# A change to a kernel

A Trainium2 kernel in raw Bass. Each change is traced through the code before it is run; then its result is given, and at the end why.

## The inputs

From the reference program:

~~~python
D_MODEL = 2048
BATCH = 1
SEQ = 512
DEPTH = 1
N_META = 16
CHUNK = 64
N_HEADS_A = 8
HEAD_DIM_K = 128
HEAD_DIM_V = 128
QK_DIM = N_HEADS_A * HEAD_DIM_K
V_DIM = N_HEADS_A * HEAD_DIM_V
CONV_K = 4
POOL_WINDOWS = (2, 4, 8, 16)
N_POOL_GROUPS = 4
POOL_GROUP_DIM = 256
POOL_DIM = N_POOL_GROUPS * POOL_GROUP_DIM
FFN_DIM = -(-(8 * D_MODEL) // (3 * 256)) * 256
RMS_EPS = 1e-6
L2_EPS = 1e-6
IN_SIZES = (QK_DIM, QK_DIM, V_DIM, V_DIM, N_HEADS_A, N_HEADS_A, POOL_DIM, D_MODEL, D_MODEL)
IN_DIM = QK_DIM * 2 + V_DIM * 2 + N_HEADS_A * 2 + POOL_DIM + D_MODEL * 2
kernel_name = 'hybrid_gated_deltanet_multiscale_pool_block'
_drawn_inputs = setup_inputs
def setup_inputs(seed: int = 0) -> dict:
    key = jax.random.key(seed)
    ks = jax.random.split(key, 20)
    f32 = jnp.float32
    nrm = lambda k, shape, scale: jax.random.normal(k, shape, f32) * scale
    gain = lambda k, shape: 1.0 + 0.02 * jax.random.normal(k, shape, f32)
    dt_init = jnp.exp(jax.random.uniform(ks[5], (DEPTH, N_HEADS_A), f32, np.log(1e-3), np.log(1e-1)))
    return {
        'x': nrm(ks[0], (BATCH, SEQ, D_MODEL), 1.0),
        'meta_tokens': nrm(ks[1], (N_META, D_MODEL), 1.0),
        'norm_mix_w': gain(ks[2], (DEPTH, D_MODEL)),
        'w_in': nrm(ks[3], (DEPTH, D_MODEL, IN_DIM), D_MODEL ** -0.5),
        'conv_w': nrm(ks[4], (DEPTH, CONV_K, 2 * QK_DIM + V_DIM), CONV_K ** -0.5),
        'a_log': jnp.log(jax.random.uniform(ks[6], (DEPTH, N_HEADS_A), f32, 1.0, 16.0)),
        'dt_bias': dt_init + jnp.log(-jnp.expm1(-dt_init)),
        'o_norm_w': gain(ks[7], (DEPTH, HEAD_DIM_V)),
        'w_proj_a': nrm(ks[8], (DEPTH, V_DIM, D_MODEL), V_DIM ** -0.5),
        'pool_w': nrm(ks[9], (DEPTH, N_POOL_GROUPS, POOL_GROUP_DIM, POOL_GROUP_DIM), POOL_GROUP_DIM ** -0.5),
        'pool_scale': gain(ks[10], (DEPTH, POOL_DIM)),
        'w_proj_b': nrm(ks[11], (DEPTH, POOL_DIM, D_MODEL), POOL_DIM ** -0.5),
        'w_out': nrm(ks[12], (DEPTH, D_MODEL, D_MODEL), D_MODEL ** -0.5),
        'norm_ffn_w': gain(ks[13], (DEPTH, D_MODEL)),
        'w_ffn_gate': nrm(ks[14], (DEPTH, D_MODEL, FFN_DIM), D_MODEL ** -0.5),
        'w_ffn_up': nrm(ks[15], (DEPTH, D_MODEL, FFN_DIM), D_MODEL ** -0.5),
        'w_ffn_down': nrm(ks[16], (DEPTH, FFN_DIM, D_MODEL), FFN_DIM ** -0.5),
        'norm_final_w': gain(ks[17], (D_MODEL,)),
    }
def setup_inputs(seed=0):
    import zlib
    import numpy as np
    out = dict(_drawn_inputs(seed))
    spreads = {}
    factors = {'norm_mix_w': 3.821,
     'o_norm_w': 27.66,
     'pool_scale': 22.708,
     'norm_ffn_w': 14.935,
     'norm_final_w': 7.997}
    for name, (base, spread) in spreads.items():
        noise = np.random.default_rng([zlib.crc32(name.encode()), seed]).standard_normal(out[name].shape)
        drawn = base * np.exp(spread * noise) if base else spread * noise
        out[name] = __import__('jax').numpy.asarray(drawn.astype(out[name].dtype))
    for name, factor in factors.items():
        out[name] = (out[name] * factor).astype(out[name].dtype)
    return out
~~~

## The kernel

This version passes the check below. Parts that the changes do not touch are left out, as marked.

~~~python
from contextlib import ExitStack
import numpy as np
import concourse.bass as bass
from concourse import mybir
from concourse.alu_op_type import AluOpType as ALU
F32 = mybir.dt.float32
F32R = mybir.dt.float32r
ACT = mybir.ActivationFunctionType
AX = mybir.AxisListType
P = 128
META = 16
SEQ = 512
TOK = META + SEQ
HALF = TOK // 2
D = 2048
KT = D // P
HEADS = 8
QT, K_T, VT = 0, HEADS, 2 * HEADS
CONV = 4
POOL_GROUPS = 4
FFN = 5632
# ... lines 22 to 27 stand in the diff
COL_GATES = COL_P + POOL_GROUPS * 2 * P
SLOTS = 4
CHUNK = 1024
# ... lines 31 to 36 stand in the diff
N_MERGE = D // UNIT
N_OUT = D // BLOCK
N_FFN = FFN // BLOCK
TT = SEQ // P
CH = SEQ // P
# ... lines 42 to 48 stand in the diff
FREE = dict(a_copied=2, conv_done=2, qkv_ready=2, gate_freed=2, gates_stored=16, o_stored=1, p_copied=2,
            z_silu=2, z_y=2, z_lo=2, ya_gated=2, yb_gated=2, merged_sum=2, h1_ready=TT, h2_ready=TT,
            silu_ready=2, act_y=2, act_lo=2)
G_A = 0
# ... lines 53 to 60 left out
rows_landed ab_landed small_landed poolw_landed scalew_landed
consts_built rows_turned vectors_ready vectors_more
x_squared x_rms_a x_rms x_diag x_turned x_weighted x_hi x_lo x_lo_v
# ... lines 64 to 70 stand in the diff
beta_k_ready vb_ready kd_factor kd_ready
kk_done kq_done nt_ready pt_ready level_masked s_products rhs_ready qs_ready
# ... lines 73 to 84 left out
def hybrid_block(nc, x, meta_tokens, norm_mix_w, w_in, conv_w, a_log, dt_bias, o_norm_w, w_proj_a, pool_w,
                 pool_scale, w_proj_b, w_out, norm_ffn_w, w_ffn_gate, w_ffn_up, w_ffn_down, norm_final_w, out):
    ctx = ExitStack()
    with ctx:
        S = {n: ctx.enter_context(nc.semaphore(n)) for n in SEMAPHORES}
# ... lines 90 to 93 left out
        def place(name, shape, dtype=F32, at=None):
            size = int(np.prod(shape[1:])) * 4
            offset = top[0] if at is None else at
            if at is None:
                top[0] += (size + 63) // 64 * 64
            return nc.alloc_sbuf_tensor_at(name, shape, dtype, offset=offset)
# ... lines 100 to 102 left out
        ident = place("ident", [P, P])
# ... lines 104 to 107 left out
        levels = place("levels", [P, LEVELS, P])
        minus_half = place("minus_half", [P, 16])
        zero = minus_half[:, 12:16]
        vec_a = place("vec_a", [P, CONV * 3 * HEADS])
# ... lines 112 to 114 left out
        g_all = place("g_all", [P, CH + 1, HEADS])
        b_all = place("b_all", [P, CH + 1, HEADS])
# ... lines 117 to 119 left out
        small = place("small", [P, 160])
        state_at = top[0]
        state = place("state", [P, HEADS, P])
        hn_at = top[0]
        hn_hi = place("hn_hi", [P, KT, TOK], F32R)
        hn_lo = place("hn_lo", [P, KT, TOK], F32R)
        qkv_at = top[0]
        qkv = place("qkv", [P, 3 * HEADS, TOK])
        kv_at = qkv_at + HEADS * TOK * 4
        v_at = kv_at + HEADS * TOK * 4
        tmp_at = top[0]
        B = [place(f"gdn{i}", [P, GH, P]) for i in range(14)]
        top[0] = tmp_at + 16 * SEQ * 4
        ext_at = top[0]
# ... lines 134 to 137 left out
        x_junk = place("x_junk", [P, D], at=qkv_at + (TT + 1) * D * 4)
        rows_a = place("rows_a", [CONV * 3 * HEADS, P], at=qkv_at + (TT + 2) * D * 4)
# ... lines 140 to 161 stand in the diff
        pooled = place("pooled", [P, HEADS, SEQ], at=v_at)
        zt = place("zt", [P, 2, SEQ], at=ext_at)
        zy = place("zy", [P, 2, SEQ], at=ext_at + 4096)
# ... lines 165 to 186 left out
        PS = ctx.enter_context(nc.psum_tensor("psum", [P, 8, 512], F32))
        def bank(i, heads=GH):
            return PS[:, i, :].rearrange("p (h c) -> p h c", h=4)[:, 0:heads, :]
        def last_bank(t, b):
            return PS[:, (4 if b == 0 else 0) + t, :]
        def zb_bank(i):
# ... lines 193 to 198 stand in the diff
            return g_static % SLOTS
        gcur, bcur = (small[:, 0:8], small[:, 130:138]), (small[:, 8:16], small[:, 138:146])
        norm_s, norm_e, norm_r = small[:, 16:24], small[:, 24:32], small[:, 32:40]
        sums = small[:, 40:56]
        egc, egl, ged, nbeg = small[:, 56:60], small[:, 60:64], small[:, 64:68], small[:, 68:72]
# ... lines 204 to 215 stand in the diff
        def blocks_of(b, l, odd):
# ... lines 217 to 219 left out
        w_in_v = w_in[0].rearrange("(k p) n -> p k n", p=P)
# ... lines 221 to 235 left out
        def _(sp):
            def load_x(u, src, rows):
                sp.dma_start(xt[u][0:rows, :], src).then_inc(x_landed[u], 16)
            def load(g, g_static, src, k):
                if not (isinstance(g, int) and g < SLOTS):
                    sp.wait_ge(S["lo_ready"], g - (SLOTS - 1))
                s = slot(g_static)
                sp.dma_start(raw[s][:].rearrange("p (k n) -> p k n", k=k), src).then_inc(landed[s], 16)
# ... lines 244 to 247 left out
            sp.dma_start(rows_a[:, :], conv_w[0].rearrange("j (m p) -> (j m) p", p=P)).then_inc(S["rows_landed"], 16)
            at = 0
            for v, n in ((norm_mix_w[0], KT), (norm_ffn_w[0], KT), (pool_scale[0], HEADS), (o_norm_w[0], 1)):
                sp.dma_start(rows_b[at:at + n, :], v.rearrange("(m p) -> m p", p=P)).then_inc(S["rows_landed"], 16)
                at += n
# ... lines 253 to 266 stand in the diff
            with sp.Fori(0, N_POOL) as u:
                for c in range(4):
                    load(G_P + 4 * u + c, c, w_in_v[:, 4 * c:4 * c + 4, bass.ds(COL_P + UNIT * u, UNIT)], 4)
# ... lines 270 to 272 left out
            sp.wait_ge(S["gates_stored"], FREE["gates_stored"] + 16 * N_GATES)
# ... lines 274 to 326 left out
        def _(pool):
            built = [0]
            def const(ins):
                built[0] += 1
                ins.then_inc(S["consts_built"], 1)
                pool.wait_ge(S["consts_built"], built[0])
# ... lines 333 to 375 left out
            for dst, src, w in ((meta_upper[:], upper[:], META), (meta_block[:], ones[:], META),
                                (meta_sel[:], ones[:, 0:HEADS], 1)):
                dv, sv = (a.rearrange("p (n w) -> p n w", w=w) for a in (dst, src))
                const(pool.affine_select(out=dv, in_=sv, compare_op=ALU.is_ge, fill=0.0, base=0,
# ... lines 380 to 405 stand in the diff
                    pool.tensor_copy(B[b][:], qkv[:, t0 + h0:t0 + h0 + GH, tok]).then_inc(S["staged"], 1)
                pool.tensor_copy(gcur[hf], g_all[:, row, :].rearrange("p o h -> p (o h)")).then_inc(S["staged"], 1)
                pool.tensor_copy(bcur[hf], b_all[:, row, :].rearrange("p o h -> p (o h)")).then_inc(S["staged"], 1)
            def gdn_pool(n, hf, following):
# ... lines 410 to 419 left out
                for l in range(LEVELS):
# ... lines 421 to 424 left out
                    if l >= 1:
                        if l >= 2:
                            pool.wait_ge(S["tt_product"], LEVELS * v + l - 1)
                        dead = blocks_of(XB[l % 2][:], l, 1)
                        if l == 2:
                            pool.wait_ge(S["t_ready"], (LEVELS - 1) * v + 1)
                        nothing = zero.unsqueeze(2).unsqueeze(3).broadcast_to(dead.shape)
                        pool.tensor_tensor(dead, nothing, nothing, ALU.mult).then_inc(S["x_cleared"], 1)
                    if l == 3 and following is not None:
# ... lines 434 to 441 stand in the diff
            gdn_pool(CH - 1, 0, (CH - 1, 1))
            gdn_pool(CH - 1, 1, None)
            pool.wait_ge(S["state_ready"], 2 * CH + 1)
# ... lines 445 to 449 left out
            for i in range(HEADS):
# ... lines 451 to 453 left out
                for l in range(g + 1):
                    s = 1 << l
                    dst = win[l % 2]
# ... lines 457 to 478 left out
        def _(act):
# ... lines 480 to 503 left out
            act.activation(vec_a[:], PS[:, 0, 0:CONV * 3 * HEADS], ACT.Copy).then_inc(S["vectors_ready"], 1)
            act.activation(vec_b[:], PS[:, 1, 0:2 * KT + HEADS + 1], ACT.Copy).then_inc(S["vectors_ready"], 1)
            for u in range(TT + 1):
                if 2 <= u + 1 <= TT:
                    square_tile(u + 1)
                hi_quads(u, xy, x_tokens(u), META if u == 0 else P)
# ... lines 510 to 517 stand in the diff
                            act.wait_ge(S["conv_done"], FREE["conv_done"] + 2 * u + m - 1)
                            act.activation(conv_in[m][:, CONV - 1:CONV - 1 + TOK].rearrange("p (a b) -> p a b", a=2),
                                           PS[:, 2 * m:2 * m + 2, 0:HALF], ACT.Copy).then_inc(S["a_copied"], 1)
# ... lines 521 to 530 stand in the diff
            act.activation(alog_b[:], alog_b[:], ACT.Exp).then_inc(S["ab_act"], 1)
            act.wait_ge(S["ab_vec"], 2)
# ... lines 533 to 549 stand in the diff
                act.wait_ge(S["qkv_turned"], 3 * v + 1)
                act.activation(B[12][:], bank(0), ACT.Square).then_inc(S["q_squared"], 1)
                act.wait_ge(S["qkv_turned"], 3 * v + 2)
                act.activation(B[13][:], bank(1), ACT.Square).then_inc(S["k_squared"], 1)
# ... lines 554 to 690 left out
            for n, (count, t, part, width) in enumerate(pieces):
# ... lines 692 to 694 left out
                first = 0 if part == 0 else D // 2 + BLOCK * (part - 1)
# ... lines 696 to 698 left out
        def _(dve):
# ... lines 700 to 725 left out
            for u in range(TT + 1):
                if 2 <= u + 1 <= TT:
                    diagonal(u + 1)
                weight_quads(u, xy, nmix, x_tokens(u), META if u == 0 else P)
# ... lines 730 to 745 stand in the diff
                                else:
                                    dve.wait_ge(S["conv_step"], 3 * r + j)
                                    ins = dve.scalar_tensor_tensor(conv_acc[m][:], src, tap, conv_acc[m][:],
# ... lines 749 to 760 stand in the diff
            bc5 = [P, CH + 1, HEADS]
            dve.tensor_tensor(ab_t[0][:], lg[:, :, HEADS:], dtb_b[:].unsqueeze(1).broadcast_to(bc5), ALU.add) \
                .then_inc(S["ab_vec"], 1)
            dve.wait_ge(S["ab_vec"], 1)
            dve.scalar_tensor_tensor(ab_t[1][:], ab_t[0][:], -1.0, ab_t[0][:], ALU.mult, ALU.min) \
                .then_inc(S["ab_vec"], 1)
            dve.wait_ge(S["ab_act"], 4)
            dve.scalar_tensor_tensor(ab_t[3][:], ab_t[0][:], 0.0, ab_t[2][:], ALU.max, ALU.add).then_inc(S["ab_vec"], 1)
# ... lines 769 to 818 stand in the diff
                bh = bcur[hf][:, h0:h0 + GH]
                dve.wait_ge(S["q_squared"], v + 1)
                dve.tensor_reduce(norm_s[:, 0:GH], B[12][:], AX.X, ALU.add).then_inc(S["norms_a"], 1)
                dve.wait_ge(S["k_squared"], v + 1)
                dve.tensor_reduce(norm_s[:, GH:], B[13][:], AX.X, ALU.add).then_inc(S["norms_a"], 1)
# ... lines 824 to 898 left out
                for b in range(GH):
                    ins = dve.scalar_tensor_tensor(state[:, h0 + b, :], state[:, h0 + b, :], egl[:, b:b + 1],
# ... lines 901 to 1010 left out
            def down(g, u, blocks=N_OUT):
                for blk in range(blocks):
                    for c in range(2):
                        if c == 1:
                            for t in range(TT):
# ... lines 1016 to 1018 left out
                                dst = h[:, t, BLOCK * blk:BLOCK * (blk + 1)]
# ... lines 1020 to 1030 left out
            for t in range(TT):
                for b in range(2):
                    dve.wait_ge(S["down_done"], (TT - 1) * (N_OUT * N_FFN - 2) + 2 * t + b + 1)
                    dve.wait_ge(S["h2_ready"], FREE["h2_ready"] + TT * (N_OUT * N_FFN - 2))
                    dst = h[:, t, BLOCK * (2 + b):BLOCK * (3 + b)]
# ... lines 1036 to 1048 left out
        def _(pe):
# ... lines 1050 to 1057 left out
                                        diag[u % (TT + 1)][0:rows, 0:rows], start=True, stop=True)
                    ins.then_inc(S["x_turned"], 1)
# ... lines 1060 to 1068 stand in the diff
                        for m in range(2):
                            for k in range(4):
                                kt = 4 * c + k
                                hi, lo = halves(kt)
                                w = [t[c][:].rearrange("p (k n) -> p k n", k=4)[:, k, P * m:P * (m + 1)]
                                     for t in (whi, wlo)]
                                for j, (lhs, mv) in enumerate(((w[0], hi[i]), (w[0], lo[i]), (w[1], hi[i]))):
                                    ins = pe.matmul(outs(m)[i], lhs, mv, start=kt == 0 and j == 0,
                                                    stop=kt == KT - 1 and j == 2)
                            if i == 1 and m == 0 and c == 3:
                                ins.then_inc(S[done], 1)
                        if i == 1:
                            ins.then_inc(S["chunk_used"], 1)
            def chunk_products(g, g_static, j, n_chunks, moving, outs, done, freed, used=True):
                s = slot(g_static)
                pe.wait_ge(S["lo_ready"], g + 1)
                for m in range(2):
                    if j == 0:
                        freed(m)
                    for k in range(4):
                        kt = 4 * j + k
                        hi, lo = moving(kt)
                        w = [t[s][:].rearrange("p (k n) -> p k n", k=4)[:, k, P * m:P * (m + 1)] for t in (whi, wlo)]
                        for i, (lhs, mv) in enumerate(((w[0], hi), (w[0], lo), (w[1], hi))):
                            for o, r in zip(outs(m), mv):
                                ins = pe.matmul(o, lhs, r, start=kt == 0 and i == 0,
                                                stop=kt == 4 * n_chunks - 1 and i == 2)
                            end = k == 3 and i == 2
                            if end and m == 0 and j == n_chunks - 1:
                                ins.then_inc(S[done], 1)
                            if end and m == 1:
                                ins.then_inc(S["chunk_used"], 1)
                            yield
            def run(products):
                for _ in products:
                    pass
            def token_chunk(g, g_static, k0, n_k, lhs_of, banks, done, freed):
                s = slot(g_static)
                pe.wait_ge(S["lo_ready"], g + 1)
                for t in range(TT):
                    if k0 == 0:
                        freed(t)
                    for k in range(2):
                        hi, lo = lhs_of(k0 + k, t)
                        w = [b[s][:, BLOCK * k:BLOCK * (k + 1)] for b in (whi, wlo)]
                        first, last = k0 + k == 0, k0 + k == n_k - 1
# ... lines 1115 to 1129 left out
            def hn_halves(kt):
                return tuple([b[:, kt, HALF * i:HALF * (i + 1)] for i in range(2)] for b in (hn_hi, hn_lo))
            def hn_real(kt):
# ... lines 1133 to 1187 stand in the diff
                pe.wait_ge(S["staged"], 5 * v + 5)
                pe.wait_ge(S["state_ready"], v + 1)
                for j, b in enumerate((7, 8, 6)):
                    if j == 2:
                        pe.wait_ge(S["o_stored"], FREE["o_stored"] + v)
                    for i in range(GH):
# ... lines 1194 to 1397 left out
~~~

## The check

Each version is built for the chip and then run in the instruction-level simulator with its race detector on. The run must end, and the outputs must be finite and agree with the reference within bounds. A version can fail by a data race, a semaphore race, a deadlock, NaN or inf, wrong values, a read of memory that it has not written, or a refusal by the build. The simulator fills memory that was never written with NaN and refuses most reads of bytes that still belong to an earlier tile. The race detector takes semaphore waits and drains, with what follows from them, as order. Queue order serves between TensorE's matmuls and transposes, except in the row-tile case below; on another engine it does not order a compute instruction's write after an earlier compute instruction's read, whatever the distance. It also counts as data races, when nothing orders them, two engines on one PSUM bank and 32-partition quadrant, reads included; two matmuls from different row tiles of one tiling mode into one bank and quadrant; and two Pool instructions in which different Q7 cores both read or both write the same 16 partitions, the cores being counted from each operand's start partition. A wait on an engine's compute instruction covers its earlier compute instructions. Most reads of SBUF or PSUM bytes last written under another tensor's name are refused, padding included.

## Change 1, to the kernel above

~~~diff
--- before.py
+++ after.py
@@ -22,6 +22,7 @@
 RMS_EPS = 1e-6
 L2_EPS = 1e-6
 NEG = -1e30
+COL_K = HEADS * P
 COL_Z = 3 * HEADS * P
 COL_AB = COL_Z + HEADS * P
 COL_P = COL_AB + 2 * HEADS
@@ -31,6 +32,8 @@
 UNIT = 256
 BLOCK = 512
 N_A = 3 * HEADS * P // UNIT
+N_KV = 2 * HEADS * P // UNIT
+N_BESIDE = 2
 N_POOL = HEADS * P // UNIT
 N_Z = HEADS * P // UNIT
 N_GATES = 2 * D // UNIT
@@ -42,7 +45,7 @@
 GH = 4
 LEVELS = 7
 META_LEVELS = 4
-N_CONSTS = 17 + 3 * LEVELS
+N_CONSTS = 16 + 3 * LEVELS
 STEPS = 24
 BODY_CHUNKS = N_GATES * 4 // CH
 PIECE = 24 * BODY_CHUNKS // (2 * STEPS)
@@ -64,7 +67,7 @@
 h_squared h_summed
 hi_ready lo_ready chunk_used
 a_done a_copied conv_step conv_done qkv_ready
-ab_hi ab_lo ab_meta ab_meta_copied ab_done logits_copied ab_vec ab_act
+ab_hi ab_lo ab_product ab_copied ab_done logits_copied ab_vec ab_act
 meta_staged meta_pe meta_vec meta_act meta_pool
 staged qkv_turned gates_summed q_squared k_squared norms_a norms_summed norms_ready q_eps_ready
 sums_copied g_differenced g_masked decay_exp decay_ready last_differenced decays_small nbeg_ready
@@ -140,22 +143,24 @@
         rows_b = place("rows_b", [2 * KT + HEADS + 1, P], at=qkv_at + (TT + 2) * D * 4 + 512)
         xy = [place(f"xy{i}", [P, 4, P], at=tmp_at + i * 2048) for i in range(4)]
         diag = [place(f"diag{i}", [P, P], at=ext_at + 4608 + 512 * i) for i in range(TT + 1)]
-        conv_in = [place(f"conv_in{i}", [P, TOK + CONV - 1], at=tmp_at + 8192 + i * 2176) for i in range(2)]
-        conv_acc = [place(f"conv_acc{i}", [P, TOK], at=tmp_at + 8192 + (2 + i) * 2176) for i in range(2)]
-        ab_raw = place("ab_raw", [P, KT, 2 * HEADS], at=tmp_at + 17408)
-        ab_h = place("ab_h", [P, KT, 2 * HEADS], F32R, at=tmp_at + 18432)
-        ab_l = place("ab_l", [P, KT, 2 * HEADS], F32R, at=tmp_at + 19456)
-        lg = place("lg", [P, CH + 1, 2 * HEADS], at=tmp_at + 20480)
-        ab_t = [place(f"ab_t{i}", [P, CH + 1, HEADS], at=tmp_at + 20864 + 192 * i) for i in range(4)]
-        alog_b = place("alog_b", [P, HEADS], at=tmp_at + 21760)
-        dtb_b = place("dtb_b", [P, HEADS], at=tmp_at + 21824)
-        meta_upper = place("meta_upper", [P, P], at=ext_at)
-        meta_block = place("meta_block", [P, P], at=ext_at + 512)
-        meta_neg = place("meta_neg", [P, P], at=ext_at + 1024)
-        meta_sel = place("meta_sel", [P, HEADS], at=ext_at + 1536)
-        meta_rep = place("meta_rep", [META, P], at=ext_at + 2048)
-        meta_lg = place("meta_lg", [META, 2 * HEADS], at=ext_at + 2560)
+        conv_in = [place(f"conv_in{i}", [P, TOK + CONV - 1], at=tmp_at + 20480 + i * 2176) for i in range(2)]
+        conv_acc = [place(f"conv_acc{i}", [P, TOK], at=tmp_at + 20480 + (2 + i) * 2176) for i in range(2)]
+        ab_raw = place("ab_raw", [P, KT, 2 * HEADS], at=ext_at)
+        ab_h = place("ab_h", [P, KT, 2 * HEADS], F32R, at=ext_at + 1024)
+        ab_l = place("ab_l", [P, KT, 2 * HEADS], F32R, at=ext_at + 2048)
+        lg = place("lg", [P, CH + 1, 2 * HEADS], at=ext_at + 3072)
+        ab_t = [place(f"ab_t{i}", [P, CH + 1, HEADS], at=ext_at + 3392 + 192 * i) for i in range(4)]
+        alog_b = place("alog_b", [P, HEADS], at=ext_at + 4224)
+        dtb_b = place("dtb_b", [P, HEADS], at=ext_at + 4288)
+        ab_cm = place("ab_cm", [2 * HEADS, SEQ], at=tmp_at)
+        ab_cm_meta = place("ab_cm_meta", [2 * HEADS, HEADS, META], at=tmp_at + 2048)
+        meta_upper = place("meta_upper", [P, P], at=tmp_at + 29184)
+        meta_block = place("meta_block", [P, P], at=tmp_at + 29184 + 512)
+        meta_neg = place("meta_neg", [P, P], at=tmp_at + 29184 + 1024)
+        meta_sel = place("meta_sel", [P, HEADS], at=tmp_at + 29184 + 1536)
         meta_u = place("meta_u", [P, HEADS, P], at=ext_at + 4096)
+        (m_k, m_v, m_square, m_decay, m_kd, m_beta_v, m_x, m_t, m_nt, m_tt) = (B[i // 4][:, i % 4, :] for i in range(10))
+        m_level = B[3]
         o_hi = place("o_hi", [P, HEADS, SEQ], F32R, at=tmp_at)
         o_lo = place("o_lo", [P, HEADS, SEQ], F32R, at=tmp_at + HEADS * SEQ * 4)
         p_in = place("p_in", [P, HEADS, TOK], at=kv_at)
@@ -193,6 +198,8 @@
             return PS[:, 2 + i % 6, :]
         def tile_of(b, i):
             return b[:, i, :] if isinstance(i, int) else b[:, bass.ds(i, 1), :].rearrange("p o t -> p (o t)")
+        def first_tile(u, q):
+            return 2 * u - 2 * N_KV if q else 2 * u + K_T
         def x_tokens(u):
             return slice(0, META) if u == 0 else slice(META + P * (u - 1), META + P * u)
         def slot(g_static):
@@ -204,12 +211,10 @@
         gld, ged_k, beta_k = small[:, 72:76], small[:, 88:92], small[:, 92:96]
         q_eps = norm_r[:, 0:GH]
         osum, omean, orms = small[:, 76:80], small[:, 80:84], small[:, 84:88]
-        m_g, m_b, m_gs, m_ss, m_se, m_r = (small[:, 96 + i:97 + i] for i in range(6))
-        m_sums, m_eg, m_nd, m_ed, m_sel8 = (small[:, 104:106], small[:, 106:107], small[:, 107:108],
-                                            small[:, 108:109], small[:, 112:120])
+        m_g, m_b, m_bk, m_ss, m_se, m_r, m_edk = (small[:, 96 + i:97 + i] for i in range(7))
+        m_sums, m_nd, m_ed, m_sel8 = small[:, 104:106], small[:, 107:108], small[:, 108:109], small[:, 112:120]
         m_sel8b = small[:, 120:128]
         rms_s = small[:, 108:108 + TT]
-        m_egl = small[:, 128:129]
         ssf = small[:, 96:96 + 3 * TT]
         def heads_of(v, width=P):
             return v.unsqueeze(2).broadcast_to([P, GH, width])
@@ -253,14 +258,15 @@
             for t in range(1, TT):
                 load_x(t + 1, x_v[:, t, :], P)
             for c in range(4):
-                load(c, c, w_in_v[:, 4 * c:4 * c + 4, 0:UNIT], 4)
+                load(c, c, w_in_v[:, 4 * c:4 * c + 4, COL_K:COL_K + UNIT], 4)
             sp.dma_start(ab_raw[:, :, :], w_in_v[:, :, COL_AB:COL_AB + 2 * HEADS]).then_inc(S["ab_landed"], 16)
             sp.dma_start(alog_b[:, :], a_log[0].partition_broadcast(P)).then_inc(S["small_landed"], 16)
             sp.dma_start(dtb_b[:, :], dt_bias[0].partition_broadcast(P)).then_inc(S["small_landed"], 16)
             sp.dma_start(poolw[:, :, :, :], pool_w[0].rearrange("g (k p) d -> p g k d", p=P)).then_inc(S["poolw_landed"], 16)
-            with sp.Fori(1, N_A) as u:
-                for c in range(4):
-                    load(G_A + 4 * u + c, c, w_in_v[:, 4 * c:4 * c + 4, bass.ds(UNIT * u, UNIT)], 4)
+            for first, end, col in ((1, N_KV, COL_K), (N_KV, N_A, -N_KV * UNIT)):
+                with sp.Fori(first, end) as u:
+                    for c in range(4):
+                        load(G_A + 4 * u + c, c, w_in_v[:, 4 * c:4 * c + 4, bass.ds(UNIT * u + col, UNIT)], 4)
             with sp.Fori(0, N_GATES) as u:
                 for c in range(4):
                     load(G_GATES + 4 * u + c, c, w_in_v[:, 4 * c:4 * c + 4, bass.ds(COL_GATES + UNIT * u, UNIT)], 4)
@@ -380,26 +386,24 @@
                                          pattern=[[-META, HEADS], [0, w]], channel_multiplier=1))
                 const(pool.affine_select(out=dv, in_=dv, compare_op=ALU.is_ge, fill=0.0, base=META - 1,
                                          pattern=[[META, HEADS], [0, w]], channel_multiplier=-1))
-            const(pool.tensor_copy(meta_rep[:].rearrange("p (h c) -> p h c", h=HEADS),
-                                   ident[0:META, 0:META].unsqueeze(1).broadcast_to([META, HEADS, META])))
             const(pool.tensor_scalar(meta_neg[:], meta_upper[:], -1.0, -NEG, ALU.add, ALU.mult))
-            pool.wait_ge(S["qkv_ready"], FREE["qkv_ready"] + 2 * N_A)
-            pool.tensor_copy(B[1][:, 0, :].rearrange("p (h c) -> p h c", h=HEADS), qkv[:, K_T:K_T + HEADS, 0:META]) \
-                .then_inc(S["meta_staged"], 1)
-            pool.tensor_copy(B[2][:, 0, :].rearrange("p (h c) -> p h c", h=HEADS), qkv[:, VT:VT + HEADS, 0:META]) \
-                .then_inc(S["meta_staged"], 1)
+            pool.wait_ge(S["qkv_ready"], FREE["qkv_ready"] + 2 * N_KV)
+            for dst, t0 in ((m_k, K_T), (m_v, VT)):
+                pool.tensor_copy(dst.rearrange("p (h c) -> p h c", h=HEADS), qkv[:, t0:t0 + HEADS, 0:META]) \
+                    .then_inc(S["meta_staged"], 1)
             pool.wait_ge(S["meta_vec"], 4)
             pool.tensor_tensor(m_r, m_se, minus_half[:, 0:1], ALU.pow).then_inc(S["meta_pool"], 1)
-            pool.wait_ge(S["meta_vec"], 12)
+            pool.wait_ge(S["meta_vec"], 14)
             for l in range(META_LEVELS):
-                pool.tensor_tensor(B[4][:, l, :], B[11][:, 0, :], levels[:, l, :], ALU.mult) \
-                    .then_inc(S["meta_pool"], 1)
+                pool.tensor_tensor(m_level[:, l, :], m_nt, levels[:, l, :], ALU.mult).then_inc(S["meta_pool"], 1)
             def stage(n, hf):
                 h0 = GH * hf
                 v = 2 * n + hf
                 tok = bass.ds(META + P * n, P) if not isinstance(n, int) else slice(META + P * n, META + P * (n + 1))
                 row = bass.ds(n + 1, 1) if not isinstance(n, int) else slice(n + 1, n + 2)
-                if not (isinstance(n, int) and v == 0):
+                if isinstance(n, int) and n == 0:
+                    pool.wait_ge(S["qkv_ready"], FREE["qkv_ready"] + 2 * N_KV + GH)
+                else:
                     pool.wait_ge(S["s_products"], 2 * v)
                     pool.wait_ge(S["rhs_ready"], GH * v)
                 for b, t0 in ((7, QT), (8, K_T), (6, VT)):
@@ -434,8 +438,8 @@
                         stage(*following)
                 pool.wait_ge(S["o_mean"], v + 1)
                 pool.tensor_tensor(orms, omean, minus_half[:, 0:GH], ALU.pow).then_inc(S["o_rms"], 1)
-            pool.wait_ge(S["state_ready"], 1)
             stage(0, 0)
+            pool.wait_ge(S["qkv_ready"], FREE["qkv_ready"] + 2 * N_A)
             with pool.Fori(0, CH - 1) as n:
                 gdn_pool(n, 0, (n, 1))
                 gdn_pool(n, 1, (n + 1, 0))
@@ -510,8 +514,11 @@
                 if u >= 2:
                     split(u - 2, u - 2)
             split(SLOTS - 1, SLOTS - 1)
-            with act.Fori(0, N_A) as u:
+            act.wait_ge(S["ab_landed"], 16)
+            act.activation(ab_h[:], ab_raw[:], ACT.Copy).then_inc(S["ab_hi"], 1)
+            def a_unit(u, q, beside=lambda c: None):
                 for c in range(4):
+                    beside(c)
                     if c == 3:
                         for m in range(2):
                             act.wait_ge(*unit_tile(m, "a_done", u, G_A + 4 * u + 3))
@@ -521,10 +528,8 @@
                     split(G_A + 4 * u + c + 4, c)
                 for m in range(2):
                     act.wait_ge(S["conv_done"], FREE["conv_done"] + 2 * u + m + 1)
-                    act.activation(qkv[:, bass.ds(2 * u + m, 1), :].rearrange("p o t -> p (o t)"), conv_acc[m][:],
-                                   ACT.Silu).then_inc(S["qkv_ready"], 1)
-            act.wait_ge(S["ab_landed"], 16)
-            act.activation(ab_h[:], ab_raw[:], ACT.Copy).then_inc(S["ab_hi"], 1)
+                    act.activation(tile_of(qkv, first_tile(u, q) + m), conv_acc[m][:], ACT.Silu).then_inc(S["qkv_ready"], 1)
+            a_unit(0, False)
             act.wait_ge(S["logits_copied"], 1)
             act.activation(b_all[:], lg[:, :, 0:HEADS], ACT.Sigmoid).then_inc(S["ab_act"], 1)
             act.wait_ge(S["small_landed"], 32)
@@ -533,17 +538,25 @@
             act.activation(ab_t[1][:], ab_t[1][:], ACT.Exp).then_inc(S["ab_act"], 1)
             act.wait_ge(S["ab_act"], 3)
             act.activation(ab_t[2][:], ab_t[1][:], ACT.Ln, bias=1.0).then_inc(S["ab_act"], 1)
-            act.wait_ge(S["meta_pe"], 1)
-            act.activation(B[12][:, 0, :], PS[:, 1, 0:P], ACT.Square).then_inc(S["meta_act"], 1)
-            act.wait_ge(S["meta_vec"], 8)
-            act.activation(m_eg, m_sums[:, 0:1], ACT.Exp).then_inc(S["meta_act"], 1)
-            act.activation(m_ed, m_nd, ACT.Exp).then_inc(S["meta_act"], 1)
-            act.activation(B[9][:, 0, :], B[9][:, 0, :], ACT.Exp).then_inc(S["meta_act"], 1)
-            act.wait_ge(S["meta_pe"], 3)
-            act.activation(B[8][:, 0, :], PS[:, 1, 0:P], ACT.Copy).then_inc(S["meta_act"], 1)
-            act.wait_ge(S["meta_pe"], META_LEVELS * 3 + 5)
-            for i in range(2):
-                act.activation(state[:, 4 * i:4 * i + 4, :], bank(2 + i), ACT.Copy).then_inc(S["meta_act"], 1)
+            with act.Fori(1, N_KV) as u:
+                a_unit(u, False)
+            with act.Fori(N_KV, N_A - N_BESIDE) as u:
+                a_unit(u, True)
+            def meta_act():
+                act.wait_ge(S["meta_pe"], 1)
+                act.activation(m_square, PS[:, 7, 0:P], ACT.Square).then_inc(S["meta_act"], 1)
+                act.wait_ge(S["meta_vec"], 8)
+                act.activation(m_ed, m_nd, ACT.Exp).then_inc(S["meta_act"], 1)
+                act.activation(m_decay, m_decay, ACT.Exp).then_inc(S["meta_act"], 1)
+                for _ in range(5):
+                    yield
+                act.wait_ge(S["meta_pe"], 16)
+                for i in range(2):
+                    act.activation(state[:, 4 * i:4 * i + 4, :], bank(4 + i), ACT.Copy).then_inc(S["meta_act"], 1)
+                yield
+            meta_steps = meta_act()
+            for u in range(N_A - N_BESIDE, N_A):
+                a_unit(u, True, lambda c: next(meta_steps) if c > 0 else None)
             def gdn_act(n, hf):
                 v = 2 * n + hf
                 h0 = GH * hf
@@ -730,16 +743,25 @@
                 if u >= 2:
                     split(u - 2, u - 2)
             split(SLOTS - 1, SLOTS - 1)
+            dve.wait_ge(S["ab_hi"], 1)
+            dve.tensor_tensor(ab_l[:], ab_raw[:], ab_h[:].bitcast(F32), ALU.subtract).then_inc(S["ab_lo"], 1)
+            dve.wait_ge(S["ab_product"], 1)
+            dve.tensor_copy(ab_cm_meta[:], PS[0:2 * HEADS, 4, 0:META].unsqueeze(1).broadcast_to([2 * HEADS, HEADS, META])) \
+                .then_inc(S["ab_copied"], 1)
+            dve.tensor_copy(ab_cm[:, 0:HALF - META], PS[0:2 * HEADS, 4, META:HALF]).then_inc(S["ab_copied"], 1)
+            dve.tensor_copy(ab_cm[:, HALF - META:], PS[0:2 * HEADS, 5, 0:HALF]).then_inc(S["ab_copied"], 1)
             dve.wait_ge(S["vectors_more"], 2)
-            with dve.Fori(0, N_A) as u:
+            def a_unit(u, q, beside=lambda c: None):
                 for c in range(4):
+                    beside(c)
                     if c == 3:
                         for m in range(2):
                             dve.wait_ge(S["a_copied"], FREE["a_copied"] + 2 * u + m + 1)
                             dve.wait_ge(S["qkv_ready"], FREE["qkv_ready"] + 2 * u + m - 1)
                             r = 2 * u + m
                             for j in range(CONV):
-                                tap = vec_a[:, bass.ds(3 * HEADS * j + r, 1)]
+                                column = 3 * HEADS * j + first_tile(u, q) + m
+                                tap = vec_a[:, column:column + 1] if isinstance(u, int) else vec_a[:, bass.ds(column, 1)]
                                 src = conv_in[m][:, j:j + TOK]
                                 if j == 0:
                                     ins = dve.tensor_scalar(conv_acc[m][:], src, tap, None, ALU.mult)
@@ -749,12 +771,9 @@
                                                                    ALU.mult, ALU.add)
                                 ins.then_inc(S["conv_done"] if j == CONV - 1 else S["conv_step"], 1)
                     split(G_A + 4 * u + c + 4, c)
-            dve.wait_ge(S["ab_hi"], 1)
-            dve.tensor_tensor(ab_l[:], ab_raw[:], ab_h[:].bitcast(F32), ALU.subtract).then_inc(S["ab_lo"], 1)
-            dve.wait_ge(S["ab_meta"], 1)
-            dve.tensor_copy(meta_lg[:], PS[0:META, 5, 0:2 * HEADS]).then_inc(S["ab_meta_copied"], 1)
+            a_unit(0, False)
             dve.wait_ge(S["ab_done"], 1)
-            dve.tensor_copy(lg[:], PS[:, 4, 0:(CH + 1) * 2 * HEADS].rearrange("p (t c) -> p t c", c=2 * HEADS)) \
+            dve.tensor_copy(lg[:], PS[:, 6, 0:(CH + 1) * 2 * HEADS].rearrange("p (t c) -> p t c", c=2 * HEADS)) \
                 .then_inc(S["logits_copied"], 1)
             dve.wait_ge(S["logits_copied"], 1)
             dve.wait_ge(S["small_landed"], 32)
@@ -769,50 +788,60 @@
             dve.wait_ge(S["ab_vec"], 3)
             dve.scalar_tensor_tensor(g_all[:], ab_t[3][:], -1.0, alog_b[:].unsqueeze(1).broadcast_to(bc5),
                                      ALU.mult, ALU.mult).then_inc(S["ab_vec"], 1)
-            steps = [0]
-            def meta(ins):
-                steps[0] += 1
-                ins.then_inc(S["meta_vec"], 1)
-                dve.wait_ge(S["meta_vec"], steps[0])
-            dve.wait_ge(S["consts_built"], N_CONSTS)
-            dve.wait_ge(S["ab_vec"], 4)
-            meta(dve.tensor_tensor(m_sel8, g_all[:, 0, :], meta_sel[:], ALU.mult))
-            meta(dve.tensor_reduce(m_g, m_sel8, AX.X, ALU.add))
-            dve.wait_ge(S["meta_act"], 1)
-            meta(dve.tensor_reduce(m_ss, B[12][:, 0, :], AX.X, ALU.add))
-            meta(dve.tensor_scalar(m_se, m_ss, L2_EPS, None, ALU.add))
-            dve.wait_ge(S["meta_pe"], 2)
-            meta(dve.tensor_copy(m_sums, PS[:, 4, 0:2]))
-            meta(dve.scalar_tensor_tensor(B[9][:, 0, :], PS[:, 3, 0:P], m_sums[:, 0:1], meta_upper[:],
-                                          ALU.subtract, ALU.mult))
-            meta(dve.tensor_tensor(B[9][:, 0, :], B[9][:, 0, :], meta_neg[:], ALU.add))
-            meta(dve.tensor_tensor(m_nd, m_sums[:, 1:2], m_sums[:, 0:1], ALU.subtract))
-            meta(dve.tensor_tensor(m_sel8b, b_all[:, 0, :], meta_sel[:], ALU.mult))
-            meta(dve.tensor_reduce(m_b, m_sel8b, AX.X, ALU.add))
-            dve.wait_ge(S["meta_pool"], 1)
-            meta(dve.tensor_scalar(B[3][:, 0, :], PS[:, 1, 0:P], m_r, None, ALU.mult))
-            dve.wait_ge(S["meta_pe"], 4)
-            dve.wait_ge(S["meta_act"], 4)
-            meta(dve.tensor_tensor(B[11][:, 0, :], PS[:, 0, 0:P], B[9][:, 0, :], ALU.mult))
-            meta(dve.tensor_scalar(B[5][:, 0, :], B[3][:, 0, :], m_ed, None, ALU.mult))
-            meta(dve.tensor_scalar(B[6][:, 0, :], PS[:, 2, 0:P], m_b, None, ALU.mult))
-            xb, tb, ttb = B[7][:, 0, :], B[10][:, 0, :], B[0][:, 0, :]
-            dve.wait_ge(S["meta_pe"], 5)
-            meta(dve.tensor_scalar(xb, PS[:, 0, 0:P], m_b, None, ALU.mult))
-            meta(dve.tensor_tensor(tb, ident[:], xb, ALU.subtract))
-            dve.wait_ge(S["meta_pe"], 6)
-            meta(dve.tensor_tensor(ttb, ident[:], PS[:, 1, 0:P], ALU.subtract))
-            for l in range(1, META_LEVELS):
-                dve.wait_ge(S["meta_pe"], 3 * l + 4)
-                meta(dve.tensor_scalar(xb, PS[:, 0, 0:P], m_b, None, ALU.mult))
-                dve.wait_ge(S["meta_pe"], 3 * l + 6)
-                meta(dve.tensor_tensor(tb, tb, PS[:, 2, 0:P], ALU.subtract))
-                meta(dve.tensor_tensor(ttb, ttb, PS[:, 1, 0:P], ALU.subtract))
-            dve.wait_ge(S["meta_pe"], 3 * META_LEVELS + 4)
-            meta(dve.tensor_tensor(meta_u[:], PS[:, 0, 0:P].unsqueeze(1).broadcast_to([P, HEADS, P]),
-                                   meta_sel[:].unsqueeze(2).broadcast_to([P, HEADS, P]), ALU.mult))
-            dve.wait_ge(S["meta_act"], 7)
-            dve.memset(m_sel8b, 0.0).then_inc(S["state_ready"], 1)
+            with dve.Fori(1, N_KV) as u:
+                a_unit(u, False)
+            with dve.Fori(N_KV, N_A - N_BESIDE) as u:
+                a_unit(u, True)
+            def meta_dve():
+                count = [0]
+                def meta(ins):
+                    count[0] += 1
+                    ins.then_inc(S["meta_vec"], 1)
+                    dve.wait_ge(S["meta_vec"], count[0])
+                dve.wait_ge(S["consts_built"], N_CONSTS)
+                dve.wait_ge(S["ab_vec"], 4)
+                meta(dve.tensor_tensor(m_sel8, g_all[:, 0, :], meta_sel[:], ALU.mult))
+                meta(dve.tensor_reduce(m_g, m_sel8, AX.X, ALU.add))
+                dve.wait_ge(S["meta_act"], 1)
+                meta(dve.tensor_reduce(m_ss, m_square, AX.X, ALU.add))
+                meta(dve.tensor_scalar(m_se, m_ss, L2_EPS, None, ALU.add))
+                dve.wait_ge(S["meta_pe"], 3)
+                meta(dve.tensor_copy(m_sums, PS[:, 5, P:P + 2]))
+                meta(dve.scalar_tensor_tensor(m_decay, PS[:, 5, 0:P], m_sums[:, 0:1], meta_upper[:],
+                                              ALU.subtract, ALU.mult))
+                meta(dve.tensor_tensor(m_decay, m_decay, meta_neg[:], ALU.add))
+                meta(dve.tensor_tensor(m_nd, m_sums[:, 1:2], m_sums[:, 0:1], ALU.subtract))
+                meta(dve.tensor_tensor(m_sel8b, b_all[:, 0, :], meta_sel[:], ALU.mult))
+                meta(dve.tensor_reduce(m_b, m_sel8b, AX.X, ALU.add))
+                dve.wait_ge(S["meta_pool"], 1)
+                meta(dve.tensor_tensor(m_bk, m_b, m_r, ALU.mult))
+                dve.wait_ge(S["meta_act"], 3)
+                meta(dve.tensor_tensor(m_edk, m_ed, m_r, ALU.mult))
+                meta(dve.tensor_scalar(m_decay, m_decay, m_r, None, ALU.mult))
+                meta(dve.tensor_tensor(m_nt, PS[:, 6, 0:P], m_decay, ALU.mult))
+                meta(dve.tensor_scalar(m_kd, PS[:, 7, 0:P], m_edk, None, ALU.mult))
+                meta(dve.tensor_scalar(m_beta_v, PS[:, 4, 0:P], m_b, None, ALU.mult))
+                yield
+                for l in range(META_LEVELS):
+                    dve.wait_ge(S["meta_pe"], 3 * l + 3 + (l == 0))
+                    meta(dve.tensor_scalar(m_x, PS[:, 6, 0:P], m_bk, None, ALU.mult))
+                    if l == 0:
+                        meta(dve.tensor_tensor(m_t, ident[:], m_x, ALU.subtract))
+                    else:
+                        dve.wait_ge(S["meta_pe"], 3 * l + 4)
+                        meta(dve.tensor_tensor(m_t, m_t, PS[:, 4, 0:P], ALU.subtract))
+                    dve.wait_ge(S["meta_pe"], 3 * l + 5)
+                    meta(dve.tensor_tensor(m_tt, ident[:] if l == 0 else m_tt, PS[:, 7, 0:P], ALU.subtract))
+                    yield
+                dve.wait_ge(S["meta_pe"], 15)
+                meta(dve.tensor_tensor(meta_u[:], PS[:, 6, 0:P].unsqueeze(1).broadcast_to([P, HEADS, P]),
+                                       meta_sel[:].unsqueeze(2).broadcast_to([P, HEADS, P]), ALU.mult))
+                dve.wait_ge(S["meta_act"], 5)
+                dve.memset(m_sel8b, 0.0).then_inc(S["state_ready"], 1)
+                yield
+            meta_steps = meta_dve()
+            for u in range(N_A - N_BESIDE, N_A):
+                a_unit(u, True, lambda c: next(meta_steps) if c > 0 else None)
             def gdn_dve(n, hf):
                 v = 2 * n + hf
                 h0 = GH * hf
@@ -1060,9 +1089,11 @@
             def tiles_split(u):
                 pe.wait_ge(S["x_lo"], 2 * (u + 1))
                 pe.wait_ge(S["x_lo_v"], 2 * (u + 1))
-            def first_unit(g, halves, outs, done, last_tiles):
+            def first_unit(g, halves, outs, done, last_tiles, between=lambda: None):
                 for i in range(2):
                     tiles_split(last_tiles[i])
+                    if i == 1:
+                        between()
                     for c in range(4):
                         if i == 0:
                             pe.wait_ge(S["lo_ready"], g + c + 1)
@@ -1133,55 +1164,69 @@
                 return [hn_hi[:, kt, META:]], [hn_lo[:, kt, META:]]
             def half_banks(m):
                 return [PS[:, 2 * m + i, 0:HALF] for i in range(2)]
-            first_unit(G_A, hn_halves, half_banks, "a_done", (2, TT))
-            with pe.Fori(1, N_A) as u:
+            def ab_products():
+                pe.wait_ge(S["ab_lo"], 1)
+                for k in range(KT):
+                    hi, lo = hn_halves(k)
+                    for j, (w, mv) in enumerate(((ab_h, hi), (ab_h, lo), (ab_l, hi))):
+                        for i in range(2):
+                            ins = pe.matmul(PS[0:2 * HEADS, 4 + i, 0:HALF], w[:, k, :], mv[i], start=k == 0 and j == 0,
+                                            stop=k == KT - 1 and j == 2)
+                ins.then_inc(S["ab_product"], 1)
+            first_unit(G_A, hn_halves, half_banks, "a_done", (2, TT), ab_products)
+            pe.wait_ge(S["ab_copied"], 3)
+            pe.transpose(PS[:, 6, 0:2 * HEADS], ab_cm_meta[:].rearrange("p h t -> p (h t)"), ident[0:2 * HEADS, 0:2 * HEADS])
+            for t in range(1, CH + 1):
+                ins = pe.transpose(PS[:, 6, 2 * HEADS * t:2 * HEADS * (t + 1)], ab_cm[:, P * (t - 1):P * t],
+                                   ident[0:2 * HEADS, 0:2 * HEADS])
+            ins.then_inc(S["ab_done"], 1)
+            def a_chunk(u, c):
+                return chunk_products(G_A + 4 * u + c, c, c, 4, hn_halves, half_banks, "a_done",
+                                      lambda m: pe.wait_ge(S["a_copied"], FREE["a_copied"] + 2 * u + m - 1))
+            with pe.Fori(1, N_A - N_BESIDE) as u:
                 for c in range(4):
-                    run(chunk_products(G_A + 4 * u + c, c, c, 4, hn_halves,
-                                       half_banks, "a_done",
-                                       lambda m: pe.wait_ge(S["a_copied"], FREE["a_copied"] + 2 * u + m - 1)))
-            pe.wait_ge(S["ab_lo"], 1)
-            for t in range(CH + 1):
-                for k in range(KT):
-                    own = slice(0, META) if t == 0 else slice(META + P * (t - 1), META + P * t)
-                    dst = PS[0:META, 5, 0:2 * HEADS] if t == 0 else PS[:, 4, 2 * HEADS * t:2 * HEADS * (t + 1)]
-                    pe.matmul(dst, hn_hi[:, k, own], ab_h[:, k, :], start=k == 0, stop=False)
-                    pe.matmul(dst, hn_hi[:, k, own], ab_l[:, k, :], start=False, stop=False)
-                    ins = pe.matmul(dst, hn_lo[:, k, own], ab_h[:, k, :], start=False, stop=k == KT - 1)
-                if t == 0:
-                    ins.then_inc(S["ab_meta"], 1)
-            pe.wait_ge(S["ab_meta_copied"], 1)
-            pe.wait_ge(S["consts_built"], N_CONSTS)
-            pe.matmul(PS[:, 4, 0:2 * HEADS], meta_rep[:], meta_lg[:], start=True, stop=True).then_inc(S["ab_done"], 1)
-            pe.wait_ge(S["meta_staged"], 2)
-            pe.wait_ge(S["a_copied"], FREE["a_copied"] + 2 * N_A)
-            pe.transpose(PS[:, 1, 0:P], B[1][:, 0, :], ident[:]).then_inc(S["meta_pe"], 1)
-            pe.transpose(PS[:, 2, 0:P], B[2][:, 0, :], ident[:])
-            pe.wait_ge(S["meta_vec"], 2)
-            pe.wait_ge(S["consts_built"], N_CONSTS)
-            pe.matmul(PS[:, 3, 0:P], m_g.broadcast_to([P, P]), meta_upper[:], start=True, stop=True)
-            pe.matmul(PS[:, 4, 0:1], meta_upper[:], m_g, start=True, stop=True)
-            pe.matmul(PS[:, 4, 1:2], meta_block[:], m_g, start=True, stop=True).then_inc(S["meta_pe"], 1)
-            pe.wait_ge(S["meta_vec"], 11)
-            pe.transpose(PS[:, 1, 0:P], B[3][:, 0, :], ident[:]).then_inc(S["meta_pe"], 1)
-            pe.wait_ge(S["meta_act"], 5)
-            pe.matmul(PS[:, 0, 0:P], B[8][:, 0, :], B[8][:, 0, :], start=True, stop=True).then_inc(S["meta_pe"], 1)
-            pe.wait_ge(S["meta_pool"], 2)
-            pe.transpose(PS[:, 0, 0:P], B[4][:, 0, :], ident[:]).then_inc(S["meta_pe"], 1)
-            pe.wait_ge(S["meta_vec"], 15)
-            pe.transpose(PS[:, 1, 0:P], B[7][:, 0, :], ident[:]).then_inc(S["meta_pe"], 1)
-            for l in range(1, META_LEVELS):
-                pe.wait_ge(S["meta_pool"], l + 2)
-                pe.wait_ge(S["meta_vec"], 14 + 3 * l)
-                pe.matmul(PS[:, 0, 0:P], B[4][:, l, :], B[10][:, 0, :], start=True, stop=True).then_inc(S["meta_pe"], 1)
-                pe.wait_ge(S["meta_vec"], 15 + 3 * l)
-                pe.matmul(PS[:, 2, 0:P], B[0][:, 0, :], B[7][:, 0, :], start=True, stop=True).then_inc(S["meta_pe"], 1)
-                pe.matmul(PS[:, 1, 0:P], B[7][:, 0, :], B[0][:, 0, :], start=True, stop=True).then_inc(S["meta_pe"], 1)
-            pe.wait_ge(S["meta_vec"], 14 + 3 * META_LEVELS)
-            pe.matmul(PS[:, 0, 0:P], B[0][:, 0, :], B[6][:, 0, :], start=True, stop=True).then_inc(S["meta_pe"], 1)
-            pe.wait_ge(S["meta_vec"], 15 + 3 * META_LEVELS)
-            for i in range(2):
-                ins = pe.matmul(bank(2 + i), B[5][:, 0, :], meta_u[:, 4 * i:4 * i + 4, :], start=True, stop=True)
-            ins.then_inc(S["meta_pe"], 1)
+                    run(a_chunk(u, c))
+            def meta_pe():
+                pe.wait_ge(S["meta_staged"], 2)
+                pe.transpose(PS[:, 7, 0:P], m_k, ident[:]).then_inc(S["meta_pe"], 1)
+                pe.transpose(PS[:, 4, 0:P], m_v, ident[:])
+                pe.matmul(PS[:, 6, 0:P], m_k, m_k, start=True, stop=True).then_inc(S["meta_pe"], 1)
+                yield
+                pe.wait_ge(S["meta_vec"], 2)
+                pe.matmul(PS[:, 5, 0:P], m_g.broadcast_to([P, P]), meta_upper[:], start=True, stop=True)
+                pe.matmul(PS[:, 5, P:P + 1], meta_upper[:], m_g, start=True, stop=True)
+                pe.matmul(PS[:, 5, P + 1:P + 2], meta_block[:], m_g, start=True, stop=True).then_inc(S["meta_pe"], 1)
+                yield
+                pe.wait_ge(S["meta_pool"], 2)
+                pe.transpose(PS[:, 6, 0:P], m_level[:, 0, :], ident[:]).then_inc(S["meta_pe"], 1)
+                yield
+                pe.wait_ge(S["meta_vec"], 17)
+                pe.transpose(PS[:, 7, 0:P], m_x, ident[:]).then_inc(S["meta_pe"], 1)
+                yield
+                for l in range(1, META_LEVELS):
+                    pe.wait_ge(S["meta_pool"], l + 2)
+                    pe.wait_ge(S["meta_vec"], 15 + 3 * l)
+                    pe.matmul(PS[:, 6, 0:P], m_level[:, l, :], m_t, start=True, stop=True).then_inc(S["meta_pe"], 1)
+                    yield
+                    pe.wait_ge(S["meta_vec"], 17 + 3 * l)
+                    pe.matmul(PS[:, 4, 0:P], m_tt, m_x, start=True, stop=True).then_inc(S["meta_pe"], 1)
+                    pe.matmul(PS[:, 7, 0:P], m_x, m_tt, start=True, stop=True).then_inc(S["meta_pe"], 1)
+                    yield
+                pe.wait_ge(S["meta_vec"], 16 + 3 * META_LEVELS)
+                pe.matmul(PS[:, 6, 0:P], m_tt, m_beta_v, start=True, stop=True).then_inc(S["meta_pe"], 1)
+                yield
+                pe.wait_ge(S["meta_vec"], 17 + 3 * META_LEVELS)
+                for i in range(2):
+                    ins = pe.matmul(bank(4 + i), m_kd, meta_u[:, 4 * i:4 * i + 4, :], start=True, stop=True)
+                ins.then_inc(S["meta_pe"], 1)
+                yield
+            meta_steps = meta_pe()
+            for u in range(N_A - N_BESIDE, N_A):
+                for c in range(4):
+                    for i, _ in enumerate(a_chunk(u, c)):
+                        if c > 0 and i in (7, 15):
+                            next(meta_steps)
+            pe.wait_ge(S["state_ready"], 1)
             def gdn_pe(n, hf):
                 v = 2 * n + hf
                 h0 = GH * hf
~~~

### Trace

1. The diff, hunk by hunk.
 - Constants: `COL_K`, `N_KV` = 8, `N_BESIDE` = 2 (`N_A` = 12); `N_CONSTS` drops by one.
 - Semaphores: `ab_meta`/`ab_meta_copied` become `ab_product`/`ab_copied`.
 - SBUF: conv buffers move to tmp_at+20480, the ab tensors to ext_at, and the meta constants to tmp_at+29184. `ab_cm`, `ab_cm_meta` and the `m_*` views of B[0..3] are new.
 - `first_tile`; the small columns gain `m_bk` and `m_edk` (102).
 - SP: K/V columns load first, then Q.
 - Pool: the meta copies wait for `N_KV` units. `stage(0, 0)` waits for 22 on `qkv_ready`, then Pool waits for 26.
 - ACT and DVE: `a_unit`, with meta work spread over units 10 and 11.
 - PE: `ab_products` in banks 4 and 5, transposes in bank 6, meta work in banks 4 to 7 between chunk products, then `pe.wait_ge(S["state_ready"], 1)`.

2. Constants. One `const` call (`meta_rep`) is removed and 17 becomes 16, so the count agrees.

3. Layout. Conv buffers take 4 × 2176 = 8704 bytes, 20480 to 29184. The meta constants then run to 30752, below 32768. B[0..3] covers 0 to 8192 and B[6..8] covers 12288 to 18432, so `stage(0, 0)` misses the conv buffers. B[12] is 24576 to 26624 and `conv_acc[0]` is 24832 to 26944, so those two overlap. The ab tensors end at ext_at+4320, below `diag` at 4608. `meta_u` (4096 to 8192) covers `alog_b`, `dtb_b` and the end of `ab_t[3]`, but DVE writes it after `ab_vec` 4. Other tensors near ext_at are in left-out lines.

4. Tile order. u=0 gives tiles 8 and 9 with columns 1024 to 1279; u=7 gives 22 and 23. u=8 gives 0 and 1 with column 256·8−2048 = 0; u=11 gives 6 and 7. Tap columns use the same `first_tile`. This agrees with the loads.

5. Logits. Is `xy` dead when `ab_cm` is written? `ab_products` runs after `tiles_split(TT)`, which waits for 10 on both x_lo semaphores, so the splits from `xy` are finished. Copies: 248 columns from bank 4 and 264 from bank 5 make 512. PE waits `ab_copied` 3 before transposing. The operands are [16, 128] with a [16, 16] identity, into [128, 16] at bank 6. ACT waits `logits_copied` before its later silus, and `meta_staged` follows those, so the meta writes to bank 6 come after DVE has read `lg`'s source.

6. Can the generators run dry or lock? ACT has 5+1 yields, DVE 1+4+1, and each gets 3 calls × 2 units = 6. PE has 4+6+2 = 12 yields, against 2·3·2 = 12 calls; `chunk_products` yields 24 times, so 7 and 15 exist. DVE's first call at u=10, c=1 needs `meta_pe` 3, issued in PE chunk 41. That chunk was split during unit 9, so PE reaches it. At the last call PE issues `meta_pe` 16 in chunk 47, split in unit 10. No cycle shows.

7. Meta counters. `meta_vec`: 14 is `m_nt`, 16 is `m_beta_v`, then x/t/tt are 17/18/19 + 3l, ending at 28; `meta_u` is 29. PE waits 17, 15+3l (the previous level's t), 17+3l, 28 and 29. `meta_pe`: 4 and 5 for level 0, then 3l+3, 3l+4 and 3l+5, then 15 and 16. All match. Bank 7 keeps K transposed until `meta_vec` 17, after `m_kd` (15). The scaling also holds: `m_decay` carries one r and `m_bk` the other.

8. Early staging. `stage(0, 0)` waits 2 + 16 + 4 = 22, which is units 0 to 9, hence tiles 0 to 3 and all K/V. `g_all` and `b_all` are covered through `meta_vec` 14. That staging itself is sound.

9. What went with the removed PE block? It held `pe.wait_ge(S["a_copied"], FREE["a_copied"] + 2 * N_A)`, the wait that frees banks 0 to 3 after the last unit. Which wait now orders ACT's copy of unit 11 before PE reuses those banks? The unit 11 products fill banks 0 to 3 through `half_banks`. ACT reads them at c == 3 with `PS[:, 2 * m:2 * m + 2, 0:HALF]`, incrementing `a_copied` to 25 and 26.

10. After chunk 47 PE executes `pe.wait_ge(S["state_ready"], 1)`, and `gdn_pe(0, 0)` opens with `staged` 5 and `state_ready` 1. `staged` 5 rests on `qkv_ready` 22, which only reaches unit 9. `state_ready` 1 comes from DVE's sixth generator call, run by `beside(c)` at u=11, c=3, before DVE's `a_copied` waits. It waits `meta_act` 5, which ACT also produces in its `beside(3)`, before waiting on `a_done` and before copying. Neither wait covers ACT's reads of unit 11.

11. Does another wait intervene? In `gdn_pe` the third group waits `o_stored` at its initial value 1. The last `a_copied` wait in `chunk_products` for u=11, m=1 is 2+22+1−1 = 24, i.e. unit 10. Pool's wait for `qkv_ready` 26 stands after `stage(0, 0)`, so `staged` 5 does not inherit it. The exact destination lines of the first transposes are left out, but ACT squares `bank(0)` after `qkv_turned` 1 and `bank(1)` after 2, so PE writes those banks in this stage. ACT's read of banks 0 and 1 for unit 11 is therefore unordered with PE's next write to them. As the Trainium skill's PSUM page states, TensorE and ScalarE on one bank and quadrant at once collide, and the hardware does not arbitrate.

12. A second site in SBUF: ACT's m=0 Silu of unit 11 reads `conv_acc[0]`, then `act.activation(B[12][:], bank(0), ACT.Square)` writes overlapping bytes after waiting only `qkv_turned` 1. The chain behind that wait (steps 10 and 11) holds `qkv_ready` 22, not 25. ACT queue order does not order a write after an earlier read under the check, so this pair is unordered as well. B[13] against `conv_acc[1]` has the same shape.

13. Weighing. Layout, counters, generator counts and algebra close. The lost `a_copied` wait leaves PE free to overwrite banks 0 and 1 while ACT still has to copy unit 11, and the B[12] pair lacks order on every schedule. Wrong Q heads could follow, but the detector should report first. The forecast is a data race.

Verdict before the run: it fails with a data race (chance of passing: 4 in 100).

### Result

The version failed with a data race.

~~~text
PsumBankConflict: PSUM bank conflict (core 0): PE WRITE(psum) and the earlier Activation READ(psum) both use PSUM bank 0, partitions 0-31, and nothing orders them: the earlier instruction is Activation instruction #133 and engine PE is only synchronized with Activation instructions through #132.
Prior Instruction I-1821 : ACT Activation wait:S[conv_done]>=23 out=[dt.float32@conv_in0_112_set+3:[[531, 128], [1, 528]]] in=[dt.float32@psum_set:[[4096, 128], [512, 2], [1, 264]], 0, 1, 0] func=ActivationFunctionType.Copy  update:S[a_copied]++1
Current Instruction I-6080 :  PE Matmult wait:S[state_ready]>=R[PE_tmp_6077] out=[dt.float32@psum_set:[[4096, 128], [1, 128]]] in=[dt.float32@ident_61_set:[[128, 128], [1, 128]], dt.float32@gdn7_86_set:[[512, 128], [1, 128]]] start_tensor_calc=True stop_tensor_calc=True is_transpose=True tile_size=(128, 128) tile_position=(0, 0) 
~~~

## Trying a fix

Steps 9 to 12 found it: Activation #133 is unit 11's m=0 copy from bank 0, and PE, synchronized only through #132, starts the first `gdn_pe` transpose. A PE wait for `qkv_ready` 26 covers both copies and also step 12's Silu reads of `conv_acc`, which `a_copied` 26 alone would miss.

~~~diff
--- before.py
+++ after.py
@@ -1227,4 +1227,5 @@
                         if c > 0 and i in (7, 15):
                             next(meta_steps)
+            pe.wait_ge(S["qkv_ready"], FREE["qkv_ready"] + 2 * N_A)
             pe.wait_ge(S["state_ready"], 1)
             def gdn_pe(n, hf):
~~~

The two last Silus raise `qkv_ready` to 26 after both bank copies, so the PE transposes and the `qkv_turned` waits behind them inherit that order, B[12] and B[13] included. No deadlock appears: PE has issued chunk 47 and `meta_pe` 16 by then, and unit 11 on ACT and DVE needs nothing later from PE. The remaining risk is a hidden fault in left-out lines, such as another tensor near the moved buffers. Chance of passing: 86 in 100.

The patched version passed the check.

The pass confirms that one PE wait closes the reported pair and, through `qkv_turned`, step 12's pair, which no failing run had reported; the patched version was not run on a chip. It cures the fault. It also orders a little more than the banks ask: of ACT's work on unit 11, PE's first transposes need only the two copies out of PSUM, and they now also wait for the last two Silus. No other printed place needs mending.

## Why change 1 failed

The check's rule decides: two engines on one PSUM bank and quadrant must be ordered, and a wait covers an engine only up to the increment it counts. Before the change, PE's meta block waited for both copies of the last unit. The Trainium skill's PSUM page says that the hardware reports a collision but does not arbitrate it, and that colliding readers mostly get wrong data. A chip would be harmed whenever the two meet.

The trace in hindsight. The forecast was right. Steps 9 to 11 decided it: the removed wait, the values 24 against 26, and the two chains that stop before unit 11's copies. The failing run settles the doubt in step 11 about the left-out destination lines, since the first transpose does write bank 0.

Step 3 left the tensors near ext_at open because their lines are left out; the patched version passed with that layout unchanged.

Step 12's pair is not named by the message. The patched version orders it: ACT's write of B[12] follows `qkv_turned` 1, which PE now raises only after `qkv_ready` 26. That wait covers the last Silu reads of both `conv_acc` buffers.

To carry over. When a change removes a block that stood between two phases sharing PSUM banks or SBUF bytes, list its waits. For each bank or buffer the next phase reuses, find a remaining wait, or a chain of waits, that covers the last unit's reader, not only the unit before, and check whether an increment relied on now fires ahead of that reader.
